# A change to a kernel

A Trainium2 kernel in raw Bass. Each change is traced through the code before it is run; then its result is given, and at the end why.

## The inputs

From the reference program:

~~~python
D_MODEL = 1024
BATCH = 1
SEQ = 512
DEPTH = 2
N_META = 16
EPS = 1e-6
A_HEADS = 4
A_WIDTH = D_MODEL
A_HEAD_DIM = A_WIDTH // A_HEADS
A_CHUNK = 64
B_WIDTH = D_MODEL
B_BLOCKS = 8
B_BLOCK_DIM = B_WIDTH // B_BLOCKS
B_CONV = 4
LRU_C = 8.0
C_HEADS = D_MODEL // 128
C_QK_DIM = D_MODEL // (2 * C_HEADS)
C_V_DIM = 2 * C_QK_DIM
ROT_DIM = C_QK_DIM // 4
ROPE_THETA = 500000.0
Q_BLOCK = 128
D_FF = 4 * D_MODEL
N_AB = (DEPTH + 1) // 2
N_C = DEPTH // 2
AB_SPLITS = [A_WIDTH, A_WIDTH, A_WIDTH, A_WIDTH, A_HEADS, A_HEADS, B_WIDTH, B_WIDTH]
AB_IN = sum(AB_SPLITS)
C_SPLITS = [C_HEADS * 2 * C_QK_DIM, C_HEADS * 2 * C_QK_DIM, C_HEADS * C_V_DIM]
C_IN = sum(C_SPLITS)
HEAD_DIM = 64
N_EVEN = (DEPTH + 1) // 2
N_ODD = DEPTH // 2
NORM_EPS = 1e-6
D_FF_2 = ((8 * D_MODEL // 3 + 255) // 256) * 256
POOL_WINDOWS = (2, 4, 8, 16)
POOL_GROUPS = len(POOL_WINDOWS)
POOL_WIDTH = D_MODEL // 4
POOL_GC = POOL_WIDTH // POOL_GROUPS
ATTN_Q_HEADS = (3 * D_MODEL // 4) // HEAD_DIM
def setup_inputs(seed=0):
    out = dict(first_inputs(seed))
    for name, value in second_inputs(seed + 1).items():
        if name != "x":
            out[name + "_2"] = value
    return out
def setup_inputs(seed=0):
    import zlib
    import numpy as np
    out = dict(_drawn_inputs(seed))
    spreads = {}
    factors = {'lru_b_r': 64.0,
     'lru_b_i': 52.262,
     'ev_sink_2': 8.0,
     'cv_dw_b_2': 6.577,
     'cv_ln_g_2': 4.577,
     'cv_ln_b_2': 26.56,
     'ssm_conv_b_2': 3.775,
     'ssm_D_2': 10.31,
     'ssm_norm_w_2': 5.222}
    for name, (base, spread) in spreads.items():
        noise = np.random.default_rng([zlib.crc32(name.encode()), seed]).standard_normal(out[name].shape)
        drawn = base * np.exp(spread * noise) if base else spread * noise
        out[name] = jnp.asarray(drawn.astype(out[name].dtype))
    for name, factor in factors.items():
        out[name] = (out[name] * factor).astype(out[name].dtype)
    return out
~~~

## The kernel

This version passes the check below. Parts that the changes do not touch are left out, as marked.

~~~python
import math
from contextlib import ExitStack
import numpy as np
import concourse.bass as bass
from concourse import mybir
P = 128
D = 1024
DT = D // P
META = 16
SEQ = 512
T1 = META + SEQ
T2 = SEQ
A_HEADS, A_DIM = 4, 256
CONV1 = 4
LRU_C = 8.0
C_HEADS, C_QK, C_V = 8, 64, 128
# ... lines 17 to 22 left out
HD = 64
# ... lines 24 to 30 left out
CHUNKS = {}
def _plan():
    n = 0
    def take(name, count):
# ... lines 35 to 42 stand in the diff
        take(f"mlp0_down{p}", 8)
    for name, count in (("cq", 8), ("ck", 8), ("cv", 8), ("c_out", 8)):
        take(name, count)
    for p, f in enumerate(FF1_PARTS):
# ... lines 47 to 53 left out
    for name, count in (("eu", 2), ("eq", 6), ("ek", 2), ("ev", 2), ("e_out", 8)):
# ... lines 55 to 57 left out
    for name, count in (("ga", 4), ("gb", 4), ("dt", 1), ("xbc", 16), ("z", 8), ("o_out_g", 8), ("o_out_y", 8)):
# ... lines 59 to 75 left out
NORMS = {}
# ... lines 77 to 79 left out
    for name, size in order:
# ... lines 81 to 84 left out
def build(nc, xT, weights, vecs, mats, lru_w, pool_w, rope1, rope2, pool_inv, out, upto=99):
    f32, f32r = mybir.dt.float32, mybir.dt.float32r
    ALU, ACT, AX = mybir.AluOpType, mybir.ActivationFunctionType, mybir.AxisListType
    tt, stt, ts = nc.vector.tensor_tensor, nc.vector.scalar_tensor_tensor, nc.vector.tensor_scalar
    mm = nc.tensor.matmul
    ctx = ExitStack()
    with ctx:
# ... lines 92 to 95 left out
        H = sb("resid", [P, DT, T1])
        XH, XL = sb("x_hi", [P, DT, T1], f32r), sb("x_lo", [P, DT, T1], f32r)
        YH, YL = sb("y_hi", [P, DT, T1], f32r), sb("y_lo", [P, DT, T1], f32r)
        RAW = sb("w_raw", [P, 4, DT * P])
        WH, WL = sb("w_hi", [P, 2, DT * P], f32r), sb("w_lo", [P, 2, DT * P], f32r)
        ident = sb("ident", [P, P])
# ... lines 102 to 109 left out
        SM = sb("small", [P, 64])
        COL = sb("columns", [P, 144])
        RS, ACC = sb("scale", [P, T1]), sb("square_sum", [P, T1])
        AR = sb("arena", [P, 35 * T1])
        def area(at, tiles, width=T1):
            return AR[:, at * T1:at * T1 + tiles * width].rearrange("p (f t) -> p f t", t=width)
        G = ctx.enter_context(nc.psum_tensor("psum", [P, 8, 512], f32))
        GF = G[:, :, :].rearrange("p b n -> p (b n)")
        SCR = area(29, 6)
        SQ = [SCR[:, i, :] for i in range(2)]
        VAR, DEV = SCR[:, 4, 0:T2], SCR[:, 5, 0:T2]
        HSQ = [area(i, 1)[:, 0, :] for i in (26, 27, 28, 33)]
# ... lines 122 to 129 left out
        tile_done, psum_free = sem("tile_done"), sem("psum_free")
# ... lines 131 to 133 left out
        x_high, x_low, final_tile, updated = sem("x_high"), sem("x_low"), sem("final_tile"), sem("updated")
        term_ready = sem("term_ready")
        hn_sq, hn_sum, hn_var, hn_dev, hn_rec, hn_bc, hn_used = (sem(k) for k in (
            "hn_sq", "hn_sum", "hn_var", "hn_dev", "hn_rec", "hn_bc", "hn_used"))
        sq_in, sum_in, var_in, std_in = sem("sq_in"), sem("sum_in"), sem("var_in"), sem("std_in")
        h_ready, h_high, h_low = sem("h_ready"), sem("h_high"), sem("h_low")
# ... lines 140 to 142 left out
        st = {k: sem(k) for k in (
            "lru_w", "lru_sp", "lru_xc", "lru_ps", "lru_sg", "lru_ex", "lru_v", "lru_sq", "lru_h", "lru_ge",
            "ml_gate", "ml_abs", "ml_m", "ml_em", "ml_tr", "ml_col", "ml_vt", "ml_vc", "ml_bc", "ml_bcc",
            "ml_s", "ml_dg", "ml_d", "ml_p", "ml_pv", "ml_h", "ml_sig", "ml_og",
            "c_lam", "c_lex", "c_rot", "c_rope", "c_vt", "c_vc", "c_s", "c_mx", "c_e", "c_pd", "c_pt", "c_ptc",
            "c_pv", "c_o",
# ... lines 149 to 157 left out
        def acc(n, c):
            s = (n + c) % slots(n)
            return G[:, 2 * s:2 * s + 2, 0:T1 // 2] if is1(n) else G[:, s:s + 1, 0:T2]
        def toks(ap, n):
            return ap.rearrange("p (a t) -> p a t", a=2 if is1(n) else 1)
        def width(n):
            return T1 if is1(n) else T2
        def fours(eng, count, step, peel=False, start=0):
# ... lines 166 to 189 left out
        def stream(sp):
# ... lines 191 to 195 left out
                for c in range(4):
                    sp.wait_ge(low_ready, 4 * i + c - 3)
                    load_chunk(sp, 4 * i + c, c)
# ... lines 199 to 205 stand in the diff
            act.wait_ge(raw_loaded[(n + c) % 4], 16 * (i + (n + c) // 4 + 1))
            if n + c >= 2:
                act.wait_ge(tile_done, 4 * i + n + c - 1)
            nc.scalar.activation(WH[:, (n + c) % 2, :], RAW[:, (n + c) % 4, :], ACT.Copy).then_inc(high_ready, 1)
        def pool_stream(pool, begin, end):
            def one(n, i, c):
                pool.wait_ge(high_ready, 4 * i + n + c + 1)
                nc.gpsimd.tensor_tensor(WL[:, (n + c) % 2, :], RAW[:, (n + c) % 4, :], WH[:, (n + c) % 2, :],
                                        ALU.subtract).then_inc(low_ready, 1)
# ... lines 215 to 225 stand in the diff
                pe.wait_ge(psum_free, 4 * i + n + c - slots(n) + 1 + 4)
                o = acc(n, c)
                parts = o.shape[1]
                ws = (n + c) % 2
                last = None
                for k in range(kt):
                    for p, (wt, x) in enumerate(((WH, hi), (WH, lo), (WL, hi))):
                        for a in range(parts):
                            last = mm(o[:, a, :], wt[:, ws, k * P:k * P + P],
                                      x[:, k, a * (w // parts):(a + 1) * (w // parts)],
                                      start=(k == 0 and p == 0), stop=(k == kt - 1 and p == 2))
                last.then_inc(tile_done, 1)
            fours(pe, count, step, start=start)
        def act_idle(act, n, count, start=0):
            def step(i, c):
                if n + c + 2 + 4 * (i if isinstance(i, int) else 0) < LAST:
                    split_high(act, n + 2, i, c)
            fours(act, count, step, peel=(n + count + 2 > LAST), start=start)
        def take(dve, n, count, op):
            dve.drain()
            def step(i, c):
                dve.wait_ge(tile_done, 4 * i + n + c + 1)
                op(acc(n, c), i, c).then_inc(psum_free, 1)
# ... lines 249 to 252 left out
        def take_scaled(dve, n, count, dst, offset=0):
            w = width(n)
            take(dve, n, count, lambda ps, i, c: tt(toks(dst[:, 4 * i + c, offset:offset + w], n), ps,
                                                    toks(RS[:, 0:w], n), ALU.mult))
        def take_add(dve, n, count, dst):
            take(dve, n, count, lambda ps, i, c: tt(toks(dst[:, 4 * i + c, :], n), ps,
                                                    toks(dst[:, 4 * i + c, :], n), ALU.add))
        def take_scaled_add(dve, n, count, dst, w):
            def step(i, c):
                t = SCR[:, 4 + c % 2, 0:w]
                dve.drain()
                dve.wait_ge(tile_done, 4 * i + n + c + 1)
                tt(toks(t, n), acc(n, c), toks(RS[:, 0:w], n), ALU.mult).then_inc(psum_free, 1)
# ... lines 266 to 268 left out
        def norm_act(act, name, srcs, w, split=None, hi=None):
            q, base, size = NORMS[name]
            for f, src in enumerate(srcs):
                if base + f >= 2:
                    act.wait_ge(sum_in, base + f - 1)
                nc.scalar.activation(SCR[:, (base + f) % 2, 0:w], src, ACT.Square).then_inc(sq_in, 1)
            act.wait_ge(var_in, q + 1)
            nc.scalar.activation(SCR[:, 5, 0:w], SCR[:, 4, 0:w], ACT.Sqrt).then_inc(std_in, 1)
        def norm_pe(pe, name, w):
            q, base, size = NORMS[name]
            if q:
                pe.wait_ge(var_in, q)
            for f in range(size):
                pe.wait_ge(sq_in, base + f + 1)
# ... lines 283 to 287 left out
        def norm_dve_stats(dve, name, w, dims):
            q, base, size = NORMS[name]
            dve.wait_ge(sum_in, base + size)
            dve.drain()
            ts(SCR[:, 4, 0:w], GF[:, 2048:2048 + w], 1.0 / dims, EPS, ALU.mult, ALU.add).then_inc(var_in, 1)
# ... lines 293 to 300 stand in the diff
        def norm_split_dve(dve, srcs, gains, his, los, w, base):
            n = len(srcs)
            def make(f):
                stt(SCR[:, 2 + f % 2, 0:w], srcs[f], gains[f], SCR[:, 4, 0:w], ALU.mult,
                    ALU.mult).then_inc(h_ready, 1)
# ... lines 306 to 308 left out
            for f in range(n):
                dve.wait_ge(h_high, base + f + 1)
                if f < 2:
                    dve.drain()
                tt(los[f], SCR[:, 2 + f % 2, 0:w], his[f], ALU.subtract).then_inc(h_low, 1)
# ... lines 314 to 326 left out
        for name, size in order:
# ... lines 328 to 347 left out
        def gains(name, i):
            return [vec(name, 8 * i + f) for f in range(DT)]
        def prep_gain(name, f):
            v, i = PREP_GAIN[name]
            return vec(v, 8 * i + f)
        def square(act, name, f, src, w):
            dst = ACC if f == 0 else SQ[f % 2]
            nc.scalar.activation(dst[:, 0:w], src, ACT.Square).then_inc(squared, 1)
        def add_square(dve, name, f, w):
            dve.wait_ge(squared, SQUARES[name] + f + 1)
            dve.drain()
            last = tt(ACC[:, 0:w], ACC[:, 0:w], SQ[f % 2][:, 0:w], ALU.add)
            last.then_inc(added, 1)
        def high_part(act, name, f, w):
            r = resid(not wide(name))[f]
            nc.scalar.activation(XH[:, f, 0:w], r, ACT.Copy, scale=prep_gain(name, f)).then_inc(x_high, 1)
        def low_part(dve, name, f, w):
            r = resid(not wide(name))[f]
            dve.wait_ge(x_high, 8 * PREPS.index(name) + f + 1)
            stt(XL[:, f, 0:w], r, prep_gain(name, f), XH[:, f, 0:w], ALU.mult, ALU.subtract).then_inc(x_low, 1)
        def token_tiles(w):
            n = (w + P - 1) // P
            return [(min(P * j, w - P), P * j, min(P, w - P * j)) for j in range(n)]
        def sums_pe(pe, name, w):
            k = SUMS.index(name)
            pe.wait_ge(added, 7 * (k + 1))
            for j, (t0, _, _) in enumerate(token_tiles(w)):
# ... lines 375 to 386 left out
        def root_dve(dve, name, w, scale=1.0):
# ... lines 388 to 393 left out
        def scale_act(act, name, w, func):
            act.wait_ge(spread, SUMS.index(name) + 1)
            nc.scalar.activation(RS[:, 0:w], GF[:, 3072:3072 + w], func).then_inc(scale_ready, 1)
        SCALES = ["mix0", "mlp0", "mix1", "mlp1"]
        WIDE_SUMS = ["f0", "even", "f1", "f2", "odd", "f3"]
        def first_tiles(pe, name, n, more=None):
            p = PREPS.index(name)
            pe.wait_ge(psum_free, n + 4)
            pe.wait_ge(low_ready, n + 2)
            w = width(n)
            def passes(c, k):
                o = acc(n, c)
                parts = o.shape[1]
                for q, (wt, x) in enumerate(((WH, XH), (WH, XL), (WL, XH))):
                    for a in range(parts):
                        last = mm(o[:, a, :], wt[:, (n + c) % 2, k * P:k * P + P],
                                  x[:, k, a * (w // parts):(a + 1) * (w // parts)],
                                  start=(k == 0 and q == 0), stop=(k == DT - 1 and q == 2))
                if k == DT - 1:
                    last.then_inc(tile_done, 1)
            if is1(n):
                for k in range(DT):
                    pe.wait_ge(x_low, 8 * p + k + 1)
# ... lines 417 to 422 left out
            else:
                for k in range(DT):
                    pe.wait_ge(x_low, 8 * p + k + 1)
# ... lines 426 to 428 left out
                    src = ACC if k == 0 else SQ[k % 2]
                    mm(G[:, 4, :], ones[:, :], src[:, 0:T2], start=(k == 0), stop=(k == DT - 1)).then_inc(wide_summed, 1)
# ... lines 431 to 450 left out
        def tail_act(act, n, name, src, w, high):
            for f in range(DT):
                if n + f + 2 < LAST:
                    split_high(act, n + 2, f // 4, f % 4)
                act.wait_ge(final_tile, FINALS[name] + f + 1)
                if high:
                    high_part(act, name, f, w)
                if f > 2:
                    act.wait_ge(added, 7 * SUMS.index(name) + f - 2)
                square(act, name, f, src[f], w)
        def tail_dve(dve, n, name, w, finish, low):
            def rest(f):
# ... lines 463 to 493 left out
        def post_dve(dve, name, g, scale, y=None):
# ... lines 495 to 497 left out
            if name == "final":
                for f in range(DT):
                    stt(r[f], r[f], g[f], ps, ALU.mult, ALU.mult).then_inc(updated, 1)
                for f in range(DT):
                    low_part(dve, AFTER[name], f, T2)
            else:
                y = YF if y is None else y
                def term(f):
                    stt(SCR[:, 2 + f % 2, 0:T2], y[:, f, 0:T2], g[f], ps, ALU.mult, ALU.mult).then_inc(term_ready, 1)
# ... lines 507 to 515 left out
        def post_pool(pool, name):
            k, r = UPDATES.index(name), resid(True)
# ... lines 518 to 525 stand in the diff
                    for e in range(size):
# ... lines 527 to 572 stand in the diff
            first_tiles(pe, f"mlp{l}", CHUNKS[f"mlp{l}_up0"])
            for p, f in enumerate(FF1_PARTS):
                product(pe, CHUNKS[f"mlp{l}_up{p}"], f, XH, XL, start=0 if p else 2)
                pe.wait_ge(h_low, split_end(f"mlp{l}_{p}"))
                product(pe, CHUNKS[f"mlp{l}_down{p}"], 8, YH, YL, kt=f)
        def mlp_act(act, l):
            first_act(act, f"mlp{l}", CHUNKS[f"mlp{l}_up0"], ACT.Square)
            for p, f in enumerate(FF1_PARTS):
                n = CHUNKS[f"mlp{l}_up{p}"]
                def hidden(i, c):
                    act.wait_ge(psum_free, 4 * i + n + c + 1 + 4)
                    nc.scalar.activation(YH[:, 4 * i + c, :], SCR[:, 2 + c % 2, :], ACT.Square).then_inc(h_high, 1)
# ... lines 585 to 595 left out
        def mlp_dve(dve, l):
            first_dve(dve, f"mlp{l}", CHUNKS[f"mlp{l}_up0"])
            for p, f in enumerate(FF1_PARTS):
                n, s = CHUNKS[f"mlp{l}_up{p}"], SPLIT_AT[f"mlp{l}_{p}"][0]
                def step(i, c):
                    dve.wait_ge(tile_done, 4 * i + n + c + 1)
# ... lines 602 to 698 left out
        XB = AR[:, 0:DT * (T1 + 3)].rearrange("p (f t) -> p f t", t=T1 + 3)
        XC, GATE = area(9, 2), area(11, 8)
# ... lines 701 to 706 stand in the diff
                split_high(act, CHUNKS["gate"] + 2, i, c)
                act.wait_ge(psum_free, 4 * i + CHUNKS["gate"] + c + 1 + 4)
# ... lines 709 to 713 left out
            nc.scalar.activation(SM[:, 16:24], SM[:, 8:16], ACT.Exp, scale=-1.0).then_inc(st["lru_sp"], 1)
            for f in range(DT):
# ... lines 716 to 720 left out
                nc.scalar.activation(RG, GF[:, 2048:2048 + T1], ACT.Sigmoid, bias=vec("b_r", f))
                nc.scalar.activation(IG, GF[:, 3072:3072 + T1], ACT.Sigmoid,
                                     bias=vec("b_i", f)).then_inc(st["lru_sg"], 1)
# ... lines 724 to 733 stand in the diff
            product(pe, CHUNKS["gate"], 8, XH, XL)
            for f in range(DT):
                pe.wait_ge(st["lru_xc"], f + 1)
                if f:
                    pe.wait_ge(st["lru_sg"], f)
                last = None
                for g in range(2):
                    for a, b in pieces(0, T1):
# ... lines 742 to 747 stand in the diff
            take_scaled(dve, CHUNKS["gate"], 8, GATE)
            dve.wait_ge(st["lru_sp"], 1)
# ... lines 750 to 764 left out
            for f in range(DT):
# ... lines 766 to 768 left out
                stt(UU, UU, 1.0, TH, ALU.add, ALU.mult).then_inc(st["lru_v"], 1)
# ... lines 770 to 779 left out
                if f == 0:
                    dve.wait_ge(st["lru_ge"], DT)
                tt(SCR[:, 2 + f % 2, :], UU, GATE[:, f, :], ALU.mult).then_inc(h_ready, 1)
                dve.drain()
                dve.wait_ge(h_high, SPLIT_AT["lru"][0] + f + 1)
# ... lines 785 to 796 stand in the diff
                    pe.wait_ge(copied, f - 1)
                bank = 2048 + 1024 * (f % 2)
# ... lines 799 to 823 stand in the diff
            for j in range(N_TT):
                last = nc.tensor.transpose(GF[0:tail(j), 2048 + 4 * j:2048 + 4 * j + 4],
                                           GI[:, P * j:P * j + tail(j)], ident[0:A_HEADS, 0:A_HEADS])
# ... lines 827 to 829 left out
            for h in range(A_HEADS):
# ... lines 831 to 838 left out
                for j in range(N_TT):
                    s, r = N_TT * h + j, tail(j)
                    if j == 0:
                        pe.wait_ge(st["ml_bcc"], h + 1)
                    else:
# ... lines 844 to 850 stand in the diff
                    p = (PM0, PM1)[s % 2]
# ... lines 852 to 873 stand in the diff
            nc.scalar.activation(RE, GX, ACT.Abs)
            act.drain()
            nc.scalar.activation(RE, RE, ACT.Exp, scale=-1.0).then_inc(st["ml_abs"], 1)
            act.wait_ge(st["ml_m"], 1)
            nc.scalar.activation(EMR, RL, ACT.Exp).then_inc(st["ml_em"], 1)
            for h in range(A_HEADS):
                act.wait_ge(st["ml_bc"], h + 1)
                nc.scalar.activation(NMB, GF[:, 0:T1], ACT.Copy)
                nc.scalar.activation(EMB, GF[:, 1024:1024 + T1], ACT.Copy).then_inc(st["ml_bcc"], 1)
                act.drain()
                for j in range(N_TT):
# ... lines 885 to 889 left out
                    nc.scalar.activation(DM[0:r, c0:c0 + r], DM[0:r, c0:c0 + r], ACT.Exp).then_inc(st["ml_d"], 1)
                act.wait_ge(st["ml_pv"], h + 1)
                nc.scalar.activation(RC, GF[:, 1024:1024 + T1], ACT.Abs).then_inc(st["ml_sig"], 1)
# ... lines 893 to 908 stand in the diff
                tt(toks(row, 0), acc(CHUNKS[s], 0)[0:A_HEADS, :, :], toks(RS[0:A_HEADS, :], 0), ALU.mult)
                dve.drain()
                ts(row, row, vec(bias, 0, A_HEADS), None, ALU.add).then_inc(psum_free, 1)
# ... lines 912 to 926 left out
            ts(RL, RL, -1.0, 88.0, ALU.mult, ALU.min).then_inc(st["ml_m"], 1)
            dve.wait_ge(st["ml_tr"], 1)
            nc.vector.tensor_copy(ACOL[:, 0:16], GF[:, 2048:2064])
            nc.vector.tensor_copy(ACOL[0:META, 16:20], GF[0:META, 2064:2068]).then_inc(st["ml_col"], 1)
            for h in range(A_HEADS):
# ... lines 932 to 942 left out
                tt(RC, RC, EMB, ALU.max)
                dve.drain()
# ... lines 945 to 961 stand in the diff
        PT = AR[:, 28 * T1:28 * T1 + N_TT * P].rearrange("p (j m) -> p j m", m=P)
        ROT_W = [area(26 + i, 1)[:, 0, :] for i in range(2)]
        LAM, GAIN_C, MX, NEGM, SUM, RSUM = (SM[:, a:b] for a, b in ((40, 41), (41, 42), (42, 44), (44, 46),
                                                                   (46, 48), (48, 50)))
        def diff_steps():
            return [(C_HEADS_I, i) for C_HEADS_I in range(C_HEADS) for i in range(N_TT)]
        def diff_pe(pe):
# ... lines 969 to 975 stand in the diff
                src = (QA, KA)[f // DT]
                last = None
# ... lines 978 to 982 left out
            pe.wait_ge(st["c_vc"], DT)
# ... lines 984 to 1023 left out
            pe.wait_ge(h_low, split_end("ch"))
            product(pe, CHUNKS["c_out"], 8, YH, YL)
        def diff_act(act):
# ... lines 1027 to 1033 stand in the diff
                r, w = tail(i), min(T1, P * i + P)
                act.wait_ge(st["c_mx"], n + 1)
                if n:
# ... lines 1037 to 1039 left out
                nc.scalar.activation(P1[0:r, 0:w], GF[0:r, 1024:1024 + w], ACT.Exp, bias=NEGM[0:r, 1:2],
                                     scale=C_QK ** -0.5, accum_out=SUM[0:r, 1:2]).then_inc(st["c_e"], 1)
# ... lines 1042 to 1045 left out
                last = nc.scalar.activation(PT[:, 0:nb, 0:r],
                                            GF[:, 2048:2048 + P * nb].rearrange("p (j m) -> p j m", m=P)[:, :, 0:r],
                                            ACT.Copy)
                if i == 4:
# ... lines 1050 to 1056 stand in the diff
            cl = V[:, VEC["c_lambda"]:VEC["c_lambda"] + 256].rearrange("p (a b m) -> p a b m", a=2, b=2)
            lp = SCR[:, 2, 0:128].rearrange("p (a m) -> p a m", a=2)
            tt(lp, cl[:, :, 0, :], cl[:, :, 1, :], ALU.mult)
# ... lines 1060 to 1068 left out
            dve.wait_ge(st["c_vc"], DT)
            for f in range(2 * DT):
                src = (QA, KA)[f // DT][:, f % DT, :]
# ... lines 1072 to 1075 left out
                tt(src, ROT_W[0], ROT_W[1], ALU.add).then_inc(st["c_rope"], 1)
                dve.drain()
            for n, (h, i) in enumerate(diff_steps()):
# ... lines 1079 to 1091 left out
                stt(P0[0:r, 0:w], P0[0:r, 0:w], RSUM[0:r, 0:1], P1[0:r, 0:w], ALU.mult,
                    ALU.add).then_inc(st["c_pd"], 1)
                if i == N_TT - 1:
# ... lines 1095 to 1101 stand in the diff
        def final_act(act):
            post_act(act, "final")
        def final_dve(dve):
            post_dve(dve, "final", gains("norm_final", 0), 1.0)
        EU, EQ, EK, EV, KD = area(0, 2), area(2, 6), area(8, 2), area(10, 2), area(12, 4)
# ... lines 1107 to 1113 left out
        EMX, ENM, ESUM, ESK, ERS = (SM[:, a:a + 4] for a in (0, 4, 8, 12, 16))
# ... lines 1115 to 1118 left out
        def even_pe(pe):
# ... lines 1120 to 1122 left out
            pe.wait_ge(psum_free, CHUNKS["e_out"] + 4)
# ... lines 1124 to 1128 left out
            for f in range(10):
                if f >= 2:
                    pe.wait_ge(st["e_rope"], f - 1)
                bank = 2 * (f % 2)
# ... lines 1133 to 1184 left out
        def even_act(act):
# ... lines 1186 to 1195 left out
            for h in range(Q_HEADS):
# ... lines 1197 to 1199 left out
                for n in range(NB):
                    w = P * (band(n)[1] - band(n)[0] + 1)
                    nc.scalar.activation(EPM[:, n, 0:w], G[:, n, 0:w], ACT.Exp, bias=ENM[:, n:n + 1],
                                         scale=HD ** -0.5, accum_out=ESUM[:, n:n + 1])
# ... lines 1204 to 1214 left out
        def even_dve(dve):
# ... lines 1216 to 1242 left out
            for f in range(10):
                bank = 2 * (f % 2)
                dve.wait_ge(st["e_rot"], f + 1)
                dve.drain()
                dst = EQ[:, f, 0:T2] if f < 6 else KD[:, f - 6, 0:T2]
# ... lines 1248 to 1303 left out
        def odd_pe(pe):
# ... lines 1305 to 1323 left out
            for f in range(DT):
                bank = 5 + f % 2
# ... lines 1326 to 1708 left out
def _chunks(w, k0, kt, columns):
    m = len(columns) * P if isinstance(columns, list) else columns.stop - columns.start
    if isinstance(columns, list):
        cols = np.concatenate([np.arange(c, c + P) for c in columns])
        part = w[k0:k0 + kt * P][:, cols]
    else:
        part = w[k0:k0 + kt * P, columns]
    nt = (m + P - 1) // P
    full = np.zeros((DT * P, nt * P), w.dtype)
    full[0:kt * P, 0:m] = part
    return full.reshape(DT, P, nt, P).transpose(2, 1, 0, 3).reshape(nt, P, DT * P)
def pack_weights(x):
    out = np.zeros((N_CHUNKS, P, DT * P), np.float32)
    def put(name, *args):
# ... lines 1723 to 1733 stand in the diff
            put(f"mlp{l}_up{p}", x["mlp_w1"][l], 0, 8, slice(at * P, (at + f) * P))
            put(f"mlp{l}_down{p}", x["mlp_w2"][l], at * P, f, slice(0, D))
# ... lines 1736 to 1759 left out
def pack_vectors(x):
    v = np.zeros((P, VEC["end"]), np.float32)
    def put(name, a):
        a = np.asarray(a).reshape(-1, P).T
        v[:, VEC[name]:VEC[name] + a.shape[1]] = a
# ... lines 1765 to 1779 left out
def constants():
# ... lines 1781 to 1785 left out
    for base in (0, 64):
# ... lines 1787 to 1789 left out
    for base in (0, 64):
# ... lines 1791 to 1793 left out
    for half in range(2):
        for base in (0, 64):
            for i in range(HD):
                m[5 + half, 64 * half + i, base + i] = 1
    for half in range(2):
        m[7 + half] = m[5 + half] @ m[4]
    def tables(t, rot, theta, inv=None):
        half = rot // 2
# ... lines 1802 to 1809 left out
        for base in (0, 64):
# ... lines 1811 to 1817 left out
    for g, w in enumerate(POOL_W):
        count = np.clip(t + w - w // 2, 0, T2) - np.clip(t - w // 2, 0, T2)
# ... lines 1820 to 1832 left out
def kernel(**inputs):
# ... lines 1834 to 1837 left out
    args = [nc.dram_tensor(k, a.shape, mybir.dt.from_np(a.dtype), kind="ExternalInput").ap() for k, a in data.items()]
# ... lines 1839 to 1842 left out
~~~

## The check

Each version is built for the chip and then run in the instruction-level simulator with its race detector on. The run must end, and the outputs must be finite and agree with the reference within bounds. A version can fail by a data race, a semaphore race, a deadlock, NaN or inf, wrong values, a read of memory that it has not written, or a refusal by the build. The simulator fills memory that was never written with NaN and refuses most reads of bytes that still belong to an earlier tile. The race detector takes semaphore waits and drains, with what follows from them, as order. Queue order serves between TensorE's matmuls and transposes, except in the row-tile case below; on another engine it does not order a compute instruction's write after an earlier compute instruction's read, whatever the distance. It also counts as data races, when nothing orders them, two engines on one PSUM bank and 32-partition quadrant, reads included; two matmuls from different row tiles of one tiling mode into one bank and quadrant; and two Pool instructions in which different Q7 cores both read or both write the same 16 partitions, the cores being counted from each operand's start partition. A wait on an engine's compute instruction covers its earlier compute instructions. Most reads of SBUF or PSUM bytes last written under another tensor's name are refused, padding included.

## Change 1, to the kernel above

~~~diff
--- before.py
+++ after.py
@@ -35,8 +35,8 @@
         nonlocal n
         CHUNKS[name] = n
         n += count
-    for name, count in (("xb", 8), ("gate", 8), ("q", 8), ("k", 8), ("v", 8), ("gi", 1), ("gf", 1),
-                        ("o", 8), ("out_a", 8), ("out_b", 8)):
+    for name, count in (("xb", 8), ("gate", 8), ("qk", 16), ("v", 8), ("gi", 1), ("gf", 1),
+                        ("o", 8), ("out_lru", 8), ("out_mlstm", 8)):
         take(name, count)
     for p, f in enumerate(FF1_PARTS):
         take(f"mlp0_up{p}", f)
@@ -199,7 +199,7 @@
             for n in range(4 * full, total):
                 sp.wait_ge(low_ready, n - 3)
                 load_chunk(sp, n, n % 4)
-        STAGE_CHUNK_END = {1: "q", 2: "mlp0_up0", 3: "cq", 4: "mlp1_up0", 5: "ffn0_up0", 6: "eu", 7: "ffn1_up0",
+        STAGE_CHUNK_END = {1: "v", 2: "mlp0_up0", 3: "cq", 4: "mlp1_up0", 5: "ffn0_up0", 6: "eu", 7: "ffn1_up0",
                            8: "ffn2_up0", 9: "ga", 10: "ffn3_up0"}
         LAST = CHUNKS[STAGE_CHUNK_END[upto]] + 2 if upto in STAGE_CHUNK_END else N_CHUNKS
         def split_high(act, n, i, c):
@@ -215,11 +215,11 @@
             end = min(end, LAST)
             if end > begin:
                 fours(pool, end - begin, lambda i, c: one(begin, i, c))
-        def product(pe, n, count, hi, lo, kt=8, start=0):
+        def product(pe, n, count, hi, lo, kt=8, start=0, follow=False):
             w = width(n)
             if start >= count:
                 return
-            if not start:
+            if not start and not follow:
                 pe.wait_ge(psum_free, n + 4)
             def step(i, c):
                 pe.wait_ge(low_ready, 4 * i + n + c + 1)
@@ -293,8 +293,8 @@
             dve.wait_ge(std_in, q + 1)
             nc.vector.reciprocal(SCR[:, 4, 0:w], SCR[:, 5, 0:w])
             dve.drain()
-        def split_act(act, name, his, w):
-            for f, hi in enumerate(his):
+        def split_act(act, name, his, w, start=0):
+            for f, hi in enumerate(his, start):
                 tmp = SCR[:, 2 + f % 2, 0:w]
                 act.wait_ge(h_ready, READY_AT[name] + f + 1)
                 nc.scalar.activation(hi, tmp, ACT.Copy).then_inc(h_high, 1)
@@ -518,8 +518,10 @@
             for f in range(DT):
                 pool.wait_ge(term_ready, 8 * (k - 1) + f + 1)
                 nc.gpsimd.tensor_tensor(r[f], SCR[:, 2 + f % 2, 0:T2], r[f], ALU.add).then_inc(updated, 1)
-        def heads_pe(pe, heads, size, base, bc):
+        def heads_pe(pe, heads, size, base, bc, beside=None):
             tiles = token_tiles(T1)
+            if beside:
+                beside(0)
             for h in range(heads):
                 pe.wait_ge(hn_sq, base + size * (h + 1))
                 for j, (t0, _, _) in enumerate(tiles):
@@ -527,46 +529,71 @@
                         last = mm(G[:, 4, 5 * h + j:5 * h + j + 1], HSQ[(size * h + e) % 4][:, t0:t0 + P], ones[:, 0:1],
                                   start=(e == 0), stop=(e == size - 1))
                 last.then_inc(hn_sum, 1)
+            if beside:
+                beside(1)
             pe.wait_ge(hn_rec, 1 if base == 0 else 2)
             for h in range(heads):
+                if beside and h == heads // 2:
+                    beside(2)
                 if h >= 2:
                     pe.wait_ge(hn_used, bc + h - 1)
                 for j, (t0, t1, m) in enumerate(tiles):
-                    last = mm(GF[:, 1024 * (h % 2) + t1:1024 * (h % 2) + t1 + m],
+                    last = mm(GF[:, HB[h % 2] + t1:HB[h % 2] + t1 + m],
                               HCOL[:, 5 * h + j:5 * h + j + 1].broadcast_to([P, P]), ident[:, t1 - t0:t1 - t0 + m],
                               start=True, stop=True)
                 last.then_inc(hn_bc, 1)
-        def heads_act(act, name, heads, size, base, bc, hi):
+            if beside:
+                beside(3)
+        HB = (2048, 3072)
+        def heads_act(act, name, src, heads, size, base, bc, hi, beside=None):
             for i in range(heads * size):
                 if i >= 4:
                     act.wait_ge(hn_sum, bc + (i - 4) // size + 1)
-                nc.scalar.activation(HSQ[i % 4], QA[:, i, :], ACT.Square).then_inc(hn_sq, 1)
+                nc.scalar.activation(HSQ[i % 4], src[:, i, :], ACT.Square).then_inc(hn_sq, 1)
+            if beside:
+                beside(1)
             act.wait_ge(hn_var, 1 if base == 0 else 2)
             nc.scalar.activation(HDEV[:, 0:5 * heads], HVAR[:, 0:5 * heads], ACT.Sqrt).then_inc(hn_dev, 1)
-            split_act(act, name, [hi[:, i, :] for i in range(heads * size)], T1)
-        def heads_dve(dve, name, heads, size, dims, g, base, bc, hi, lo):
+            if not beside:
+                split_act(act, name, [hi[:, i, :] for i in range(heads * size)], T1)
+                return
+            n = heads * size
+            for k in range(2):
+                beside(2 + k)
+                split_act(act, name, [hi[:, i, :] for i in range(k * n // 2, (k + 1) * n // 2)], T1, k * n // 2)
+            beside(4)
+        def heads_dve(dve, name, src, heads, size, dims, g, base, bc, hi, lo, beside=None):
+            if beside:
+                beside(0)
             dve.wait_ge(hn_sum, bc + heads)
             ts(HVAR[:, 0:5 * heads], G[:, 4, 0:5 * heads], 1.0 / dims, EPS, ALU.mult, ALU.add).then_inc(hn_var, 1)
             dve.wait_ge(hn_dev, 1 if base == 0 else 2)
             nc.vector.reciprocal(HCOL[:, 0:5 * heads], HDEV[:, 0:5 * heads]).then_inc(hn_rec, 1)
             n = heads * size
+            if beside:
+                beside(1)
             def make(i):
                 h = i // size
                 if i % size == 0:
                     dve.wait_ge(hn_bc, bc + h + 1)
-                last = stt(SCR[:, 2 + i % 2, :], QA[:, i, :], g[i], GF[:, 1024 * (h % 2):1024 * (h % 2) + T1],
+                last = stt(SCR[:, 2 + i % 2, :], src[:, i, :], g[i], GF[:, HB[h % 2]:HB[h % 2] + T1],
                            ALU.mult, ALU.mult).then_inc(h_ready, 1)
             make(0)
-            used = 0
             for i in range(n):
                 dve.drain()
-                if i + 1 < n:
+                half = beside and i + 1 == n // 2
+                if i + 1 < n and not half:
                     make(i + 1)
                 dve.wait_ge(h_high, SPLIT_AT[name][0] + i + 1)
                 last = tt(lo[:, i, :], SCR[:, 2 + i % 2, :], hi[:, i, :], ALU.subtract).then_inc(h_low, 1)
                 if (i + 1) % size == 0:
                     dve.drain()
                     dve.sem_inc(hn_used, 1)
+                if half:
+                    beside(2)
+                    make(i + 1)
+            if beside:
+                beside(3)
             dve.drain()
         NEXT = {"mlp0": "mix1", "mlp1": "final"}
         def mlp_pe(pe, l):
@@ -701,6 +728,7 @@
         LRU_W = AR[:, 19 * T1:19 * T1 + 16 * P].rearrange("p (f m) -> p f m", m=P)
         RG, IG, AE, TH, UU, VV = (area(23 + i, 1)[:, 0, :] for i in range(6))
         DECAY = SM[:, 0:8]
+        MQ, MK = area(11, 8), area(0, 8)
         def lru_act(act):
             act_idle(act, CHUNKS["xb"], 8, start=1)
             def step(i, c):
@@ -724,10 +752,12 @@
                 act.drain()
                 nc.scalar.activation(AE, RG, ACT.Exp, scale=DECAY[:, f:f + 1])
                 nc.scalar.activation(TH, RG, ACT.Tanh, scale=DECAY[:, f:f + 1]).then_inc(st["lru_ex"], 1)
+                split_high(act, CHUNKS["qk"] + 2, f // 2, 2 * (f % 2))
                 act.wait_ge(st["lru_v"], f + 1)
                 nc.scalar.activation(VV, UU, ACT.Sqrt, scale=-1.0).then_inc(st["lru_sq"], 1)
                 act.wait_ge(h_ready, READY_AT["lru"] + f + 1)
                 nc.scalar.activation(YH[:, f, :], SCR[:, 2 + f % 2, :], ACT.Copy).then_inc(h_high, 1)
+                split_high(act, CHUNKS["qk"] + 2, f // 2, 2 * (f % 2) + 1)
         def lru_pe(pe):
             first_tiles(pe, "mix0", CHUNKS["xb"])
             product(pe, CHUNKS["xb"], 8, XH, XL, start=2)
@@ -742,6 +772,7 @@
                         last = mm(GF[:, 2048 + 1024 * g + a:2048 + 1024 * g + b], LRU_W[:, 8 * g + f, :],
                                   XC[:, f % 2, a:b], start=True, stop=True)
                 last.then_inc(st["lru_ps"], 1)
+                product(pe, CHUNKS["qk"] + 2 * f, 2, XH, XL, follow=True)
         def lru_dve(dve):
             nc.vector.memset(XB[:, :, 0:3], 0.0)
             take_scaled(dve, CHUNKS["xb"], 8, XB, offset=3)
@@ -785,12 +816,16 @@
                 tt(YL[:, f, :], SCR[:, 2 + f % 2, :], YH[:, f, :], ALU.subtract).then_inc(h_low, 1)
                 dve.drain()
                 dve.sem_inc(st["lru_h"], 1)
+                for c, dst in enumerate((MQ, MK)):
+                    n = CHUNKS["qk"] + 2 * f + c
+                    dve.wait_ge(tile_done, n + 1)
+                    tt(toks(dst[:, f, :], n), acc(n, 0), toks(RS[:, :], n), ALU.mult).then_inc(psum_free, 1)
         def tail(j):
             return min(P, T1 - P * j)
         N_TT = (T1 + P - 1) // P
         QA, KA, VF = area(0, 8), area(8, 8), area(26, 8)
         VT = AR[:, 16 * T1:16 * T1 + N_TT * D].rearrange("p (j m) -> p j m", m=D)
-        def vt_pe(pe, done, copied, n_end):
+        def vt_pe(pe, done, copied, n_end, v):
             pe.wait_ge(psum_free, n_end + 4)
             for f in range(DT):
                 if f >= 2:
@@ -799,25 +834,28 @@
                 last = None
                 for j in range(N_TT):
                     last = nc.tensor.transpose(GF[0:tail(j), bank + P * j:bank + P * j + P],
-                                               VF[:, f, P * j:P * j + tail(j)], ident[:, :])
+                                               v[:, f, P * j:P * j + tail(j)], ident[:, :])
                 last.then_inc(done, 1)
-        def vt_act(act, done, copied):
+        def vt_act(act, done, copied, vt, rest):
             for f in range(DT):
                 bank = 2048 + 1024 * (f % 2)
                 act.wait_ge(done, f + 1)
-                nc.scalar.activation(VT[:, 0:4, P * f:P * f + P],
+                nc.scalar.activation(vt[:, 0:4, P * f:P * f + P],
                                      GF[:, bank:bank + 512].rearrange("p (j m) -> p j m", m=P), ACT.Copy)
-                nc.scalar.activation(VT[0:META, 4, P * f:P * f + P], GF[0:META, bank + 512:bank + 640],
+                nc.scalar.activation(rest[0:META, P * f:P * f + P], GF[0:META, bank + 512:bank + 640],
                                      ACT.Copy).then_inc(copied, 1)
-        GI, GX, RE, RZ, RW, RL, RB, RM_ = (area(26 + i, 1)[0:A_HEADS, 0, :] for i in range(8))
+        MV = area(27, 8)
+        MVT = AR[:, 19 * T1:19 * T1 + 4 * D].rearrange("p (j m) -> p j m", m=D)
+        MVT_REST = AR[:, 8 * T1:8 * T1 + D]
+        GI, GX, RE, RZ, RW, RL, RB = (area(i, 1)[0:A_HEADS, 0, :] for i in (10, 27, 28, 29, 30, 31, 32))
         NMR, EMR = area(34, 1)[0:A_HEADS, 0, :], area(33, 1)[0:A_HEADS, 0, :]
-        NMB, EMB, DM, PM0, RC, PM1, RC2 = (area(26 + i, 1)[:, 0, :] for i in range(7))
+        NMB, EMB, DM, PM0, RC, PM1, RC2 = (area(i, 1)[:, 0, :] for i in (10, 27, 28, 29, 30, 31, 32))
         ACOL = SM[:, 0:20]
         def mlstm_pe(pe):
-            for s in ("q", "k", "v", "gi", "gf"):
+            for s in ("v", "gi", "gf"):
                 product(pe, CHUNKS[s], 1 if s in ("gi", "gf") else 8, XH, XL)
                 if s == "v":
-                    vt_pe(pe, st["ml_vt"], st["ml_vc"], CHUNKS["v"] + 8)
+                    vt_pe(pe, st["ml_vt"], st["ml_vc"], CHUNKS["v"] + 8, MV)
             pe.wait_ge(st["ml_m"], 1)
             pe.wait_ge(st["ml_vc"], DT)
             last = None
@@ -844,7 +882,7 @@
                         pe.wait_ge(st["ml_p"], s)
                     for a, b in pieces(P * j, T1):
                         for e in range(2):
-                            last = mm(GF[0:r, a:b], KA[:, 2 * h + e, P * j:P * j + r], QA[:, 2 * h + e, a:b],
+                            last = mm(GF[0:r, a:b], MK[:, 2 * h + e, P * j:P * j + r], MQ[:, 2 * h + e, a:b],
                                       start=(e == 0), stop=(e == 1))
                     last.then_inc(st["ml_s"], 1)
                     pe.wait_ge(st["ml_p"], s + 1)
@@ -852,22 +890,22 @@
                     for a, b in pieces(P * j, T1):
                         end = (3 if b <= 512 else 4)
                         for e in range(2):
+                            v = MVT[:, j, :] if j < 4 else MVT_REST
                             mm(GF[:, 2048 + 1024 * e + a:2048 + 1024 * e + b],
-                               VT[0:r, j, (2 * h + e) * P:(2 * h + e + 1) * P], p[0:r, a:b],
+                               v[0:r, (2 * h + e) * P:(2 * h + e + 1) * P], p[0:r, a:b],
                                start=(j == 0), stop=(j == end))
                         last = mm(GF[:, 1024 + a:1024 + b], ones[0:r, :], p[0:r, a:b],
                                   start=(j == 0), stop=(j == end))
                 last.then_inc(st["ml_pv"], 1)
             pe.wait_ge(st["ml_h"], A_HEADS)
             product(pe, CHUNKS["o"], 8, XH, XL)
-            heads_pe(pe, A_HEADS, 2, 0, 0)
+            heads_pe(pe, A_HEADS, 2, 0, 0,
+                     lambda k: product(pe, CHUNKS["out_lru"] + 2 * k, 2, YH, YL, follow=k > 0))
             pe.wait_ge(h_low, split_end("mh"))
-            product(pe, CHUNKS["out_a"], 8, XH, XL)
-            product(pe, CHUNKS["out_b"], 8, YH, YL)
+            product(pe, CHUNKS["out_mlstm"], 8, XH, XL)
         def mlstm_act(act):
-            for s in ("q", "k", "v"):
-                act_idle(act, CHUNKS[s], 8)
-            vt_act(act, st["ml_vt"], st["ml_vc"])
+            act_idle(act, CHUNKS["v"], 8)
+            vt_act(act, st["ml_vt"], st["ml_vc"], MVT, MVT_REST)
             act_idle(act, CHUNKS["gi"], 1)
             act_idle(act, CHUNKS["gf"], 1)
             act.wait_ge(psum_free, CHUNKS["gf"] + 1 + 4)
@@ -893,16 +931,14 @@
             def step(i, c):
                 split_high(act, CHUNKS["o"] + 2, i, c)
                 act.wait_ge(psum_free, 4 * i + CHUNKS["o"] + c + 1 + 4)
-                nc.scalar.activation(KA[:, 4 * i + c, :], KA[:, 4 * i + c, :], ACT.Sigmoid).then_inc(st["ml_og"], 1)
+                nc.scalar.activation(MK[:, 4 * i + c, :], MK[:, 4 * i + c, :], ACT.Sigmoid).then_inc(st["ml_og"], 1)
             fours(act, 8, step)
             act.wait_ge(st["ml_gate"], 1)
-            heads_act(act, "mh", A_HEADS, 2, 0, 0, XH)
-            act_idle(act, CHUNKS["out_a"], 8)
-            tail_act(act, CHUNKS["out_b"], "mlp0", [H[:, f, :] for f in range(DT)], T1, True)
+            heads_act(act, "mh", MQ, A_HEADS, 2, 0, 0, XH,
+                      lambda k: act_idle(act, CHUNKS["out_lru"] + 2 * k - 2, 2))
+            tail_act(act, CHUNKS["out_mlstm"], "mlp0", [H[:, f, :] for f in range(DT)], T1, True)
         def mlstm_dve(dve):
-            take_scaled(dve, CHUNKS["q"], 8, QA)
-            take_scaled(dve, CHUNKS["k"], 8, KA)
-            take_scaled(dve, CHUNKS["v"], 8, VF)
+            take_scaled(dve, CHUNKS["v"], 8, MV)
             dve.wait_ge(st["ml_vc"], DT)
             for s, row, bias in (("gi", GI, "i_bias"), ("gf", GX, "f_bias")):
                 dve.wait_ge(tile_done, CHUNKS[s] + 1)
@@ -945,17 +981,17 @@
                 nc.vector.reciprocal(RC2, RC)
                 dve.drain()
                 for e in range(2):
-                    last = tt(QA[:, 2 * h + e, :], GF[:, 2048 + 1024 * e:2048 + 1024 * e + T1], RC2, ALU.mult)
+                    last = tt(MQ[:, 2 * h + e, :], GF[:, 2048 + 1024 * e:2048 + 1024 * e + T1], RC2, ALU.mult)
                 last.then_inc(st["ml_h"], 1)
-            take_scaled(dve, CHUNKS["o"], 8, KA)
+            take_scaled(dve, CHUNKS["o"], 8, MK)
             dve.drain()
             dve.wait_ge(st["ml_og"], DT)
             for f in range(DT):
-                last = tt(QA[:, f, :], QA[:, f, :], KA[:, f, :], ALU.mult)
+                last = tt(MQ[:, f, :], MQ[:, f, :], MK[:, f, :], ALU.mult)
             last.then_inc(st["ml_gate"], 1)
-            heads_dve(dve, "mh", A_HEADS, 2, A_DIM, gains("mlstm_norm", 0), 0, 0, XH, XL)
-            take_add(dve, CHUNKS["out_a"], 8, H)
-            n = CHUNKS["out_b"]
+            heads_dve(dve, "mh", MQ, A_HEADS, 2, A_DIM, gains("mlstm_norm", 0), 0, 0, XH, XL,
+                      lambda k: take_add(dve, CHUNKS["out_lru"] + 2 * k, 2, H[:, 2 * k:2 * k + 2, :]))
+            n = CHUNKS["out_mlstm"]
             dve.drain()
             tail_dve(dve, n, "mlp0", T1, lambda ps, f: tt(toks(H[:, f, :], n), ps, toks(H[:, f, :], n), ALU.add), True)
         P0, P1 = (area(26 + i, 1)[:, 0, :] for i in range(2))
@@ -969,7 +1005,7 @@
             first_tiles(pe, "mix1", CHUNKS["cq"])
             for s in ("cq", "ck", "cv"):
                 product(pe, CHUNKS[s], 8, XH, XL, start=2 if s == "cq" else 0)
-            vt_pe(pe, st["c_vt"], st["c_vc"], CHUNKS["cv"] + 8)
+            vt_pe(pe, st["c_vt"], st["c_vc"], CHUNKS["cv"] + 8, VF)
             for f in range(2 * DT):
                 if f >= 2:
                     pe.wait_ge(st["c_rope"], f - 1)
@@ -1027,7 +1063,7 @@
             first_act(act, "mix1", CHUNKS["cq"])
             for s in ("cq", "ck", "cv"):
                 act_idle(act, CHUNKS[s], 8, start=1 if s == "cq" else 0)
-            vt_act(act, st["c_vt"], st["c_vc"])
+            vt_act(act, st["c_vt"], st["c_vc"], VT, VT[:, 4, :])
             act.wait_ge(st["c_lam"], 1)
             nc.scalar.activation(SM[:, 52:54], SM[:, 50:52], ACT.Exp).then_inc(st["c_lex"], 1)
             for n, (h, i) in enumerate(diff_steps()):
@@ -1050,7 +1086,7 @@
                     last = nc.scalar.activation(PT[0:META, 4, 0:r], GF[0:META, 2560:2560 + r], ACT.Copy)
                 last.then_inc(st["c_ptc"], 1)
             act.wait_ge(st["c_o"], C_HEADS)
-            heads_act(act, "ch", C_HEADS, 1, 8, A_HEADS, YH)
+            heads_act(act, "ch", QA, C_HEADS, 1, 8, A_HEADS, YH)
             tail_act(act, CHUNKS["c_out"], "mlp1", [H[:, f, :] for f in range(DT)], T1, True)
         def diff_dve(dve):
             first_dve(dve, "mix1", CHUNKS["cq"])
@@ -1095,7 +1131,7 @@
                     dve.wait_ge(st["c_pv"], n + 1)
                     nc.vector.tensor_copy(QA[:, h, :], GF[:, 3072:3072 + T1]).then_inc(st["c_o"], 1)
                 dve.drain()
-            heads_dve(dve, "ch", C_HEADS, 1, C_V, [GAIN_C] * C_HEADS, 8, A_HEADS, YH, YL)
+            heads_dve(dve, "ch", QA, C_HEADS, 1, C_V, [GAIN_C] * C_HEADS, 8, A_HEADS, YH, YL)
             n = CHUNKS["c_out"]
             dve.drain()
             tail_dve(dve, n, "mlp1", T1, lambda ps, f: tt(toks(H[:, f, :], n), ps, toks(H[:, f, :], n), ALU.add), True)
@@ -1723,11 +1759,13 @@
         c = _chunks(*args)
         out[CHUNKS[name]:CHUNKS[name] + len(c)] = c
     w = x["ab_w_in"][0]
-    for name, a, b in (("q", 0, 1024), ("k", 1024, 2048), ("v", 2048, 3072), ("o", 3072, 4096), ("gi", 4096, 4100),
+    out[CHUNKS["qk"]:CHUNKS["v"]:2] = _chunks(w, 0, 8, slice(0, 1024))
+    out[CHUNKS["qk"] + 1:CHUNKS["v"]:2] = _chunks(w, 0, 8, slice(1024, 2048))
+    for name, a, b in (("v", 2048, 3072), ("o", 3072, 4096), ("gi", 4096, 4100),
                        ("gf", 4100, 4104), ("xb", 4104, 5128), ("gate", 5128, 6152)):
         put(name, w, 0, 8, slice(a, b))
-    put("out_a", x["ab_w_out"][0], 0, 8, slice(0, D))
-    put("out_b", x["ab_w_out"][0], D, 8, slice(0, D))
+    put("out_mlstm", x["ab_w_out"][0], 0, 8, slice(0, D))
+    put("out_lru", x["ab_w_out"][0], D, 8, slice(0, D))
     for l in range(2):
         at = 0
         for p, f in enumerate(FF1_PARTS):
~~~

### Trace

1. Hunks in order.
- Plan: chunks become xb 0-7, gate 8-15, qk 16-31, v 32-39, gi 40, gf 41, o 42-49, out_lru 50-57, out_mlstm 58-65. The total stays 66.
- `STAGE_CHUNK_END[1]` becomes "v"; it is unused at `upto=99`.
- `product` gains `follow`, which drops `wait_ge(psum_free, n + 4)`.
- `split_act` gains `start`.
- `heads_pe/act/dve` gain `beside`, and `heads_act` and `heads_dve` also `src`; the broadcast moves from GF 0/1024 to `HB` 2048/3072 (banks 4-5, 6-7).
- `MQ` = area 11-18, `MK` = area 0-7.
- `lru_act`, `lru_pe`, `lru_dve` each handle two qk chunks per f.
- `vt_pe`/`vt_act` take their buffers as arguments.
- `MV` 27-34, `MVT` from 19*T1, `MVT_REST` from 8*T1, `GI` and `NMB` to area 10.
- mlstm bodies use the new names; out_lru runs beside the head norm.
- The diff-attention calls pass `QA`, `VF`, `VT`.
- `pack_weights` interleaves q and k and swaps the out names.

2. Weight pipeline. The gate step splits chunks 10-17. `lru_act` adds `split_high(qk + 2, f // 2, 2 * (f % 2) (+1))`: chunk 18+2f and 19+2f, so f=0 gives 18, 19 and f=7 gives 32, 33. `act_idle(v)` gives 34-41, gi 42, gf 43, the o step 44-51. `beside(1..4)` gives 52-53, 54-55, 56-57, 58-59, and `tail_act` starts at 60. The order is monotone, so the `high_ready` counts hold. Packing puts q tile f at chunk 16+2f and k tile f at 17+2f, which matches `enumerate((MQ, MK))`.

3. Can the LRU loop deadlock? PE trip f waits for `lru_xc` f+1 and `lru_sg` f, then runs chunks 16+2f and 17+2f. ACT's first split, chunk 18+2f, waits `tile_done >= 4i+n+c-1` = 17+2f, so chunk 16+2f must be done. That chunk was split in trip f-1 (for f=0, in the gate step). Its PSUM slot needs `psum_free >= n - slots + 5`; with two slots chunk 14+2f must be drained, which DVE does at the end of trip f-1, ahead of anything it needs from ACT trip f. The second split, 19+2f, needs chunk 17+2f done, which needs chunk 15+2f drained, also in DVE trip f-1. DVE's takes at the end of trip f need only PE trip f. The chain runs backwards in f and has no cycle. The accumulators sit in banks 0-3 and the gate matmuls in banks 4-7, so these banks are disjoint.

4. `MQ[:, f]` overlays `GATE[:, f]` (both area 11+f). DVE reads it in `tt(SCR[...], UU, GATE[:, f, :])`; `dve.drain()` follows that line and again precedes `sem_inc(lru_h)`. ACT's use of GATE is behind `wait_ge(lru_ge, DT)` at f=0. Both orders hold before the write.

5. `MK[:, f]` overlays `XB`, whose rows have pitch 531. MK tile f spans [528f, 528f+528); XB tile f+1 starts at 531f+531, which is past that end. So MK f touches XB rows f and f-1 only (f=7: 3696-4224 against row 7 at 3717-4248). The conv for row f is complete before `lru_xc` reaches f+1, PE trip f waits on that, and DVE waits for `tile_done` from the same PE trip before it writes MK. Rows f+1 and later stay intact even if the conv runs ahead.

6. mlstm arena. `MVT` runs from 10032 to 14128; `MV` starts at 27*528 = 14256. `MVT_REST` is 4224-5248, MK ends at 4224 and area 10 starts at 5280. MVT overwrites LRU_W and RG/IG/AE/TH; its ACT copies wait for `ml_vt`, which follows `psum_free >= 44`, after all LRU work on DVE. MV covers UU/VV (27, 28) and SCR (29-34); `take` opens with `dve.drain()` after DVE waited on `lru_sq` and `h_high`. GX and the rest reuse 27-34 after `dve.wait_ge(ml_vc, DT)`. `NMB` aliases `GI` at area 10, with the write behind `ml_bc`, which PE issues after the GI transposes. `HSQ` at 26 overlaps MVT's end, written only after `ml_gate`. All are views of `AR`, one tensor name.

7. `beside` counts for "mh". PE: beside(0) waits `psum_free >= 54` (o drained) and runs 50, 51. DVE beside(0) drains them with no other dependency. PE beside(1) runs 52, 53, split by ACT after its squares; the squares need `hn_sum`, which PE gives before beside(1). PE beside(2) at h=2 runs 54, 55 and needs 52, 53 drained by DVE beside(1), which precedes `make(0)`. DVE at i=3 takes 54, 55 before `make(4)`, which waits for `hn_bc` 3; PE's h=2 needs `hn_used` 1, given at i=1. ACT's beside(3) waits for `tile_done` 55, 56, reached by PE beside(2). No cycle appears. XH is overwritten by `split_act` while out_lru reads YH/YL, which are separate tensors.

8. Is the new `HB[0]` safe against the sums in `G[:, 4, ...]`? The h=0 broadcast writes bank 4 after `pe.wait_ge(hn_rec, 1 or 2)`. `hn_rec` is on the reciprocal, which is later on DVE than the `ts` that reads `G[:, 4, 0:5*heads]`, and a wait on an instruction covers earlier ones. Later heads reuse a bank pair after `hn_used >= bc + h - 1`. For "ch", bc=4 and h=2 wait for 5, the first increment after mh's four. `tiles` gives t1 = 512, m = 16 for j=4, which lands in bank 5 or 7 without crossing a bank.

9. What did the broadcast leave behind for the next user of banks 4-7? "ch" sums in bank 4 come after `hn_sq`, behind `c_o`. For HB[1], the last readers of GF 3072 (`c_o` copy, `ml_h` products) come before on the chain to `hn_rec`. After the heads, `sums_pe` waits for `added`, a later DVE instruction, so the broadcast reads are covered.

10. `product(out_mlstm)` waits `psum_free >= 62`, which DVE beside(3) delivers, and `h_low` at the end of "mh". `take_add` on `H[:, 2k:2k+2]` uses indices 0 and 1; `fours` with count 2 is left out, so its handling of a short count is not traced. H tiles get out_lru first and then out_mlstm, with a `dve.drain()` between. `split_act` with `start=4` reads `SCR[2 + f % 2]` and waits `h_ready` at f+1, matching `make`. At i=3 the deferred `make(4)` writes SCR 2, whose last readers, ACT copy 2 (`h_high` 4 waited) and DVE subtract 2 (drained), are ordered.

11. The first DVE write after the qk takes: the next trip's opening lines (766-768) are left out. The takes read PSUM and RS and write MQ/MK, which the LRU body no longer touches for rows up to f. PE reads MK and MQ after waits on later DVE instructions (`ml_m`). At `vt_pe`, banks 4-7 were last read by the sigmoids of f=7, ordered through `lru_ex`, DVE, and `psum_free >= 44`.

12. Weighing. No printed line gives a certain fault. The riskiest new access is the write of `MK[:, f]` over XB during the LRU loop; it is closed by the pitch of 531 together with `pe.wait_ge(st["lru_xc"], f + 1)` and `dve.wait_ge(tile_done, n + 1)`. Next is the broadcast into bank 4, closed by `pe.wait_ge(hn_rec, ...)`. The remaining doubt is a data race in omitted lines. The version is expected to pass.

Verdict before the run: it passes the check (chance of passing: 72 in 100).

### Result

The version failed with a data race.

~~~text
RaceCondition: Single-core race (core 0)
WRITE(x_hi) without proper synchronization with prior op READ(x_hi) which is PE instruction #3180, but this WRITE is only synchronized with PE instructions through #3175.
Prior Instruction I-15301 :  PE Matmult out=[dt.float32@psum_set+1024:[[4096, 128], [1, 264]]] in=[dt.float32r@x_hi_set:[[4224, 128], [1, 264]], dt.float32r@w_lo_set+1024:[[2048, 128], [1, 128]]] start_tensor_calc=False stop_tensor_calc=False tile_size=(128, 128) tile_position=(0, 0) 
Current Instruction I-1127 : ACT Activation wait:S[final_tile]>=1 out=[dt.float32r@x_hi_set:[[4224, 128], [1, 528]]] in=[dt.float32@resid_set:[[4224, 128], [1, 528]], 0, dt.float32@vecs_sb_set+16:[[715, 128], [1, 1]], 0] func=ActivationFunctionType.Copy  update:S[x_high]++1
~~~

## Trying a fix

The message names an ACT write of `x_hi` from offset 0, 528 wide, scaled from `resid`: `high_part` for tile 0 in `tail_act`, behind `final_tile` 1. The unordered reader is PE #3180, a `w_lo` matmul at k = 0 into PSUM offset 1024. ACT is ordered through #3175, the end of chunk 58. Five matmuls later, after two each for `WH, hi` and `WH, lo`, comes `WL, hi` of chunk 59. The change made `out_mlstm` the last product and gave it `XH, XL`, whose tiles all its chunks read while the tail refills them; `XL` has the same slip. The last product has to read `YH, YL`, so the "mh" split must go there, after `out_lru` has finished reading them. Bringing the remaining `out_lru` pairs before the broadcasts supplies that order and leaves the tail's printed overlap alone.

~~~diff
--- before.py
+++ after.py
@@ -534,6 +534,7 @@
             pe.wait_ge(hn_rec, 1 if base == 0 else 2)
             for h in range(heads):
-                if beside and h == heads // 2:
+                if beside and h == 0:
                     beside(2)
+                    beside(3)
                 if h >= 2:
                     pe.wait_ge(hn_used, bc + h - 1)
@@ -543,6 +544,4 @@
                               start=True, stop=True)
                 last.then_inc(hn_bc, 1)
-            if beside:
-                beside(3)
         HB = (2048, 3072)
         def heads_act(act, name, src, heads, size, base, bc, hi, beside=None):
@@ -555,12 +554,10 @@
             act.wait_ge(hn_var, 1 if base == 0 else 2)
             nc.scalar.activation(HDEV[:, 0:5 * heads], HVAR[:, 0:5 * heads], ACT.Sqrt).then_inc(hn_dev, 1)
-            if not beside:
-                split_act(act, name, [hi[:, i, :] for i in range(heads * size)], T1)
-                return
-            n = heads * size
-            for k in range(2):
-                beside(2 + k)
-                split_act(act, name, [hi[:, i, :] for i in range(k * n // 2, (k + 1) * n // 2)], T1, k * n // 2)
-            beside(4)
+            if beside:
+                beside(2)
+                beside(3)
+            split_act(act, name, [hi[:, i, :] for i in range(heads * size)], T1)
+            if beside:
+                beside(4)
         def heads_dve(dve, name, src, heads, size, dims, g, base, bc, hi, lo, beside=None):
             if beside:
@@ -573,4 +570,6 @@
             if beside:
                 beside(1)
+                beside(2)
+                beside(3)
             def make(i):
                 h = i // size
@@ -582,6 +581,5 @@
             for i in range(n):
                 dve.drain()
-                half = beside and i + 1 == n // 2
-                if i + 1 < n and not half:
+                if i + 1 < n:
                     make(i + 1)
                 dve.wait_ge(h_high, SPLIT_AT[name][0] + i + 1)
@@ -590,9 +588,4 @@
                     dve.drain()
                     dve.sem_inc(hn_used, 1)
-                if half:
-                    beside(2)
-                    make(i + 1)
-            if beside:
-                beside(3)
             dve.drain()
         NEXT = {"mlp0": "mix1", "mlp1": "final"}
@@ -903,5 +896,5 @@
                      lambda k: product(pe, CHUNKS["out_lru"] + 2 * k, 2, YH, YL, follow=k > 0))
             pe.wait_ge(h_low, split_end("mh"))
-            product(pe, CHUNKS["out_mlstm"], 8, XH, XL)
+            product(pe, CHUNKS["out_mlstm"], 8, YH, YL)
         def mlstm_act(act):
             act_idle(act, CHUNKS["v"], 8)
@@ -935,5 +928,5 @@
             fours(act, 8, step)
             act.wait_ge(st["ml_gate"], 1)
-            heads_act(act, "mh", MQ, A_HEADS, 2, 0, 0, XH,
+            heads_act(act, "mh", MQ, A_HEADS, 2, 0, 0, YH,
                       lambda k: act_idle(act, CHUNKS["out_lru"] + 2 * k - 2, 2))
             tail_act(act, CHUNKS["out_mlstm"], "mlp0", [H[:, f, :] for f in range(DT)], T1, True)
@@ -990,5 +983,5 @@
                 last = tt(MQ[:, f, :], MQ[:, f, :], MK[:, f, :], ALU.mult)
             last.then_inc(st["ml_gate"], 1)
-            heads_dve(dve, "mh", MQ, A_HEADS, 2, A_DIM, gains("mlstm_norm", 0), 0, 0, XH, XL,
+            heads_dve(dve, "mh", MQ, A_HEADS, 2, A_DIM, gains("mlstm_norm", 0), 0, 0, YH, YL,
                       lambda k: take_add(dve, CHUNKS["out_lru"] + 2 * k, 2, H[:, 2 * k:2 * k + 2, :]))
             n = CHUNKS["out_mlstm"]
~~~

DVE waits for `tile_done` 58 before `make(0)`, so every `h_ready` orders the new `YH` and `YL` writes after `out_lru`. The tail then fills `XH` and `XL` with no product left to read them. The risk is a deadlock: PE chunks 54 to 57 need DVE to drain 52 to 55 after its reciprocal and ACT to split after its square root, and neither waits for a broadcast. Chunk counts and order stay the same. Faults hidden behind the first remain the main doubt. Chance of passing: 84 in 100.

The patched version passed the check.

The run confirms that moving the "mh" split and `out_mlstm` to `YH, YL`, behind all of `out_lru`, removes the race; the patched version was not run on a chip. This is a cure. It gives up running `out_lru` chunks 54 to 57 among the broadcasts and the split, while chunks 50 to 53 stay beside the norm's statistics. No hunk was run alone, so the run does not prove each one necessary. That the last product "has to" read `YH, YL` holds only while the tail keeps its overlap: making the tail's writes wait for the whole last product would also order them. That `XL` has the same slip is inferred from `low_part` and the `True` passed to `tail_dve`, whose body is left out; the message names only `x_hi`.

## Why change 1 failed

The rule comes from the check and the message: a write must be ordered after every earlier read of its bytes, and a wait on one output tile orders nothing after the reads of later chunks. Before the change, the last product, `out_b`, read YH/YL, and the XH readers (`out_a`) came before it. The Trainium skill, "PSUM — Partial Sum Buffer", states that matmuls complete in program order.

A chip would be harmed (not run): ScalarE overwrites tile 0 before it splits the weights of chunk 61, so chunks 61-65 multiply the mlp0 input in that tile.

The trace in hindsight. Step 10 reached the line and checked only its entry: "`product(out_mlstm)` waits `psum_free >= 62` ... and `h_low` at the end of "mh"". It never asked who writes XH/XL while that product runs. Step 2 visited `tail_act` only for the weight counts ("`tail_act` starts at 60"). Step 7 cleared XH against out_lru only. Step 1 filed the hunk under "mlstm bodies use the new names" and did not record that the last product moved from YH/YL to XH/XL.

The unchecked assumption was that the tail's writes are disjoint from the last product's inputs. The printed `tail_act` (`if high: high_part(...)`, called with `True`) and the loop `for k in range(kt)` over `x[:, k, ...]` show the overlap. Step 12's "No printed line gives a certain fault" is therefore false. In the patched version the assumption holds: the last product reads YH/YL again, and step 7's separation of XH from out_lru is replaced by order, since the split starts only after out_lru's last chunk.

To carry over. When a change reorders products or swaps their input buffers, list what the unchanged per-tile epilogue of the last product writes and compare it with that product's inputs. A wait on output tile f does not cover the later chunks, which still read every input tile.
